# Rework of the PEER gate scatter: paired-token one-hot layout, Vector-engine products, and denser interleaving with the expert blocks

A Trainium2 kernel in Tile, reviewed for correctness before it was run.

## The reference

~~~python
import math
import jax, jax.numpy as jnp
from jax import lax
import numpy as np
D_MODEL = 2048
BATCH = 1
SEQ = 256
DEPTH = 1
HEAD_DIM = 128
ATTN_HEADS = 8
ATTN_KV_HEADS = 2
ATTN_GROUP = ATTN_HEADS // ATTN_KV_HEADS
WINDOW = 128
ATTN_BLOCK = 128
N_BUCKETS = 32
MAX_DISTANCE = 128
DN_HEADS = 8
DN_KEY_DIM = 128
DN_VAL_DIM = 128
CONV_WIDTH = 5
DN_CHUNK = 64
MIX_WIDTH = ATTN_HEADS * HEAD_DIM + DN_HEADS * DN_VAL_DIM
PEER_HEADS = 8
PEER_NKEYS = 128
PEER_EXPERTS = PEER_NKEYS * PEER_NKEYS
PEER_QDIM = 256
PEER_HALF = PEER_QDIM // 2
PEER_TOPK = 16
PEER_BLOCK = 128
DEEPNORM_ALPHA = (2.0 * DEPTH) ** 0.25
DEEPNORM_BETA = (8.0 * DEPTH) ** -0.25
LN_EPS = 1e-5
RMS_EPS = 1e-6
SPLIT_SIZES = (ATTN_HEADS * HEAD_DIM, ATTN_KV_HEADS * HEAD_DIM, ATTN_KV_HEADS * HEAD_DIM,
               DN_HEADS * DN_KEY_DIM, DN_HEADS * DN_KEY_DIM, DN_HEADS * DN_VAL_DIM, DN_HEADS * DN_VAL_DIM,
               2 * DN_HEADS, 2 * DN_HEADS)
IN_WIDTH = int(sum(SPLIT_SIZES))
SPLIT_POINTS = tuple(int(c) for c in np.cumsum(SPLIT_SIZES)[:-1])
CONV_CH = 2 * DN_HEADS * DN_KEY_DIM + DN_HEADS * DN_VAL_DIM
kernel_name = "hymba_swa_gdn_peer_deepnorm"
def _layer_norm(x, g, b):
    xf = x.astype(jnp.float32)
    mu = jnp.mean(xf, axis=-1, keepdims=True)
    var = jnp.mean(jnp.square(xf - mu), axis=-1, keepdims=True)
    return ((xf - mu) * lax.rsqrt(var + LN_EPS) * g.astype(jnp.float32) + b.astype(jnp.float32)).astype(x.dtype)
def _l2norm(t):
    return t * lax.rsqrt(jnp.sum(t * t, axis=-1, keepdims=True) + RMS_EPS)
def _t5_bucket(rel):
    nb = N_BUCKETS // 2
    max_exact = nb // 2
    ret = jnp.where(rel > 0, nb, 0)
    n = jnp.abs(rel)
    large = max_exact + (jnp.log(jnp.maximum(n, 1).astype(jnp.float32) / max_exact)
                         / math.log(MAX_DISTANCE / max_exact) * (nb - max_exact)).astype(jnp.int32)
    large = jnp.minimum(large, nb - 1)
    return ret + jnp.where(n < max_exact, n, large)
def _window_attention(q, k, v, sink, rel_bias):
    B, S = q.shape[0], q.shape[1]
    nb = S // ATTN_BLOCK
    qb = q.reshape(B, nb, ATTN_BLOCK, ATTN_KV_HEADS, ATTN_GROUP, HEAD_DIM)
    def band(t):
        tp = jnp.pad(t, ((0, 0), (ATTN_BLOCK, ATTN_BLOCK), (0, 0), (0, 0)))
        parts = [tp[:, o * ATTN_BLOCK: o * ATTN_BLOCK + S].reshape(B, nb, ATTN_BLOCK, ATTN_KV_HEADS, HEAD_DIM)
                 for o in range(3)]
        return jnp.concatenate(parts, axis=2)
    kb, vb = band(k), band(v)
    rel = jnp.arange(3 * ATTN_BLOCK)[None, :] - jnp.arange(ATTN_BLOCK)[:, None] - ATTN_BLOCK
    bias = rel_bias[_t5_bucket(rel)]
    bias = jnp.transpose(bias, (2, 0, 1)).reshape(ATTN_KV_HEADS, ATTN_GROUP, ATTN_BLOCK, 3 * ATTN_BLOCK)
    kpos = (jnp.arange(nb)[:, None] - 1) * ATTN_BLOCK + jnp.arange(3 * ATTN_BLOCK)[None, :]
    mask = (jnp.abs(rel) <= WINDOW)[None] & ((kpos >= 0) & (kpos < S))[:, None, :]
    s = (jnp.einsum('bnqhgd,bnkhd->bnhgqk', qb, kb).astype(jnp.float32) * (HEAD_DIM ** -0.5)
         + bias.astype(jnp.float32))
    s = jnp.where(mask[None, :, None, None], s, -jnp.inf)
    sk = sink.astype(jnp.float32).reshape(1, 1, ATTN_KV_HEADS, ATTN_GROUP, 1, 1)
    m = jnp.maximum(jnp.max(s, axis=-1, keepdims=True), sk)
    p = jnp.exp(s - m)
    den = jnp.sum(p, axis=-1, keepdims=True) + jnp.exp(sk - m)
    o = jnp.einsum('bnhgqk,bnkhd->bnqhgd', (p / den).astype(v.dtype), vb)
    return o.reshape(B, S, ATTN_HEADS * HEAD_DIM)
def _short_conv(x, w):
    pad = CONV_WIDTH // 2
    y = lax.conv_general_dilated(x, w[:, None, :].astype(x.dtype), window_strides=(1,),
                                 padding=((pad, pad),), dimension_numbers=('NWC', 'WIO', 'NWC'),
                                 feature_group_count=x.shape[-1])
    return jax.nn.silu(y)
def _chunk_gated_delta(q, k, v, g, beta):
    B, H, S, Dk = q.shape
    Dv = v.shape[-1]
    C = DN_CHUNK
    N = S // C
    chunks = lambda t: t.reshape((B, H, N, C) + t.shape[3:])
    q = chunks(q * (Dk ** -0.5))
    k = chunks(k)
    v = chunks(v)
    beta = chunks(beta)
    g = jnp.cumsum(chunks(g), axis=-1)
    incl = jnp.tril(jnp.ones((C, C), bool))
    strict = jnp.tril(jnp.ones((C, C), bool), -1)
    diff = g[..., :, None] - g[..., None, :]
    decay = jnp.where(incl, jnp.exp(jnp.where(incl, diff, 0.0)), 0.0)
    kb = k * beta[..., None]
    L = jnp.where(strict, jnp.einsum('bhnid,bhnjd->bhnij', kb, k) * decay, 0.0)
    eye = jnp.eye(C, dtype=L.dtype)
    T = lax.linalg.triangular_solve(L + eye, jnp.broadcast_to(eye, L.shape), left_side=True,
                                    lower=True, unit_diagonal=True)
    u = T @ (v * beta[..., None])
    w = T @ (kb * jnp.exp(g)[..., None])
    A = jnp.einsum('bhnid,bhnjd->bhnij', q, k) * decay
    qg = q * jnp.exp(g)[..., None]
    kd = k * jnp.exp(g[..., -1:] - g)[..., None]
    gl = jnp.exp(g[..., -1])
    def step(state, inp):
        qg_i, kd_i, u_i, w_i, A_i, gl_i = inp
        v_new = u_i - w_i @ state
        o = qg_i @ state + A_i @ v_new
        state = state * gl_i[..., None, None] + jnp.einsum('bhck,bhcv->bhkv', kd_i, v_new)
        return state, o
    xs = tuple(jnp.moveaxis(t, 2, 0) for t in (qg, kd, u, w, A, gl))
    _, o = lax.scan(step, jnp.zeros((B, H, Dk, Dv), q.dtype), xs)
    return jnp.moveaxis(o, 0, 2).reshape(B, H, S, Dv)
def _deltanet(dq, dk, dv, dz, dbeta, da, conv_w, a_log, dt_bias, norm_w):
    B, S = dq.shape[0], dq.shape[1]
    f32 = jnp.float32
    qkv = _short_conv(jnp.concatenate([dq, dk, dv], axis=-1), conv_w)
    q, k, v = jnp.split(qkv, [DN_HEADS * DN_KEY_DIM, 2 * DN_HEADS * DN_KEY_DIM], axis=-1)
    heads = lambda t, d: t.reshape(B, S, DN_HEADS, d).transpose(0, 2, 1, 3).astype(f32)
    q = _l2norm(heads(q, DN_KEY_DIM))
    k = _l2norm(heads(k, DN_KEY_DIM))
    v = heads(v, DN_VAL_DIM)
    beta = jax.nn.sigmoid(dbeta.astype(f32)).reshape(B, S, 2, DN_HEADS).transpose(2, 0, 3, 1)
    a = da.astype(f32).reshape(B, S, 2, DN_HEADS).transpose(2, 0, 3, 1)
    g = -jnp.exp(a_log.astype(f32))[:, None, :, None] * jax.nn.softplus(a + dt_bias.astype(f32)[:, None, :, None])
    o_fwd = _chunk_gated_delta(q, k, v, g[0], beta[0])
    flip = lambda t: jnp.flip(t, axis=2)
    o_bwd = flip(_chunk_gated_delta(flip(q), flip(k), flip(v), flip(g[1]), flip(beta[1])))
    o = (o_fwd + o_bwd).transpose(0, 2, 1, 3)
    o = o * lax.rsqrt(jnp.mean(o * o, axis=-1, keepdims=True) + RMS_EPS) * norm_w.astype(f32)
    z = dz.reshape(B, S, DN_HEADS, DN_VAL_DIM).astype(f32)
    return (o * jax.nn.silu(z)).reshape(B, S, DN_HEADS * DN_VAL_DIM).astype(dq.dtype)
def _peer(h, wq, keys, u, v):
    B, S, D = h.shape
    T = B * S
    t = h.reshape(T, D)
    q = (t @ wq).reshape(T, PEER_HEADS, 2, PEER_HALF)
    s = jnp.einsum('thpd,pkd->thpk', q, keys).astype(jnp.float32)
    sv, si = lax.top_k(s, PEER_TOPK)
    cand = (sv[:, :, 0, :, None] + sv[:, :, 1, None, :]).reshape(T, PEER_HEADS, PEER_TOPK * PEER_TOPK)
    cidx = (si[:, :, 0, :, None] * PEER_NKEYS + si[:, :, 1, None, :]).reshape(T, PEER_HEADS, PEER_TOPK * PEER_TOPK)
    top_s, top_c = lax.top_k(cand, PEER_TOPK)
    eidx = jnp.take_along_axis(cidx, top_c, axis=-1).reshape(T, PEER_HEADS * PEER_TOPK)
    gate = jax.nn.softmax(top_s, axis=-1).reshape(T, PEER_HEADS * PEER_TOPK).astype(h.dtype)
    nblk = T // PEER_BLOCK
    def block(args):
        tb, ib, gb = args
        act = jax.nn.gelu(jnp.einsum('tpd,td->tp', u[ib], tb), approximate=False)
        return jnp.einsum('tp,tpd->td', act * gb, v[ib])
    out = lax.map(block, (t.reshape(nblk, PEER_BLOCK, D),
                          eidx.reshape(nblk, PEER_BLOCK, PEER_HEADS * PEER_TOPK),
                          gate.reshape(nblk, PEER_BLOCK, PEER_HEADS * PEER_TOPK)))
    return out.reshape(B, S, D)
def _layer(x, w_in, conv_w, a_log, dt_bias, dn_norm_w, attn_sink, rel_bias, w_out,
           ln1_g, ln1_b, peer_wq, peer_keys, peer_u, peer_v, ln2_g, ln2_b):
    B, S = x.shape[0], x.shape[1]
    proj = x @ w_in
    aq, ak, av, dq, dk, dv, dz, dbeta, da = jnp.split(proj, SPLIT_POINTS, axis=-1)
    attn = _window_attention(aq.reshape(B, S, ATTN_HEADS, HEAD_DIM),
                             ak.reshape(B, S, ATTN_KV_HEADS, HEAD_DIM),
                             av.reshape(B, S, ATTN_KV_HEADS, HEAD_DIM), attn_sink, rel_bias)
    dn = _deltanet(dq, dk, dv, dz, dbeta, da, conv_w, a_log, dt_bias, dn_norm_w)
    mix = jnp.concatenate([attn, dn], axis=-1) @ w_out
    h = _layer_norm(DEEPNORM_ALPHA * x + mix, ln1_g, ln1_b)
    return _layer_norm(DEEPNORM_ALPHA * h + _peer(h, peer_wq, peer_keys, peer_u, peer_v), ln2_g, ln2_b)
def setup_inputs(seed: int = 0) -> dict:
    key = jax.random.key(seed)
    ks = jax.random.split(key, 17)
    f32 = jnp.float32
    nrm = lambda k, shape, scale: jax.random.normal(k, shape, f32) * scale
    x = nrm(ks[0], (BATCH, SEQ, D_MODEL), 1.0)
    w_in = nrm(ks[1], (DEPTH, D_MODEL, IN_WIDTH), D_MODEL ** -0.5)
    conv_w = nrm(ks[2], (DEPTH, CONV_WIDTH, CONV_CH), CONV_WIDTH ** -0.5)
    a_log = jnp.log(jax.random.uniform(ks[3], (DEPTH, 2, DN_HEADS), f32, 1.0, 16.0))
    dt = jnp.exp(jax.random.uniform(ks[4], (DEPTH, 2, DN_HEADS), f32, math.log(1e-3), math.log(1e-1)))
    dt_bias = dt + jnp.log(-jnp.expm1(-dt))
    dn_norm_w = 1.0 + nrm(ks[5], (DEPTH, DN_VAL_DIM), 0.02)
    attn_sink = nrm(ks[6], (DEPTH, ATTN_HEADS), 0.5)
    rel_bias = nrm(ks[7], (N_BUCKETS, ATTN_HEADS), 0.5)
    w_out = nrm(ks[8], (DEPTH, MIX_WIDTH, D_MODEL), MIX_WIDTH ** -0.5 * DEEPNORM_BETA)
    ln1_g = 1.0 + nrm(ks[9], (DEPTH, D_MODEL), 0.02)
    ln1_b = nrm(ks[10], (DEPTH, D_MODEL), 0.02)
    peer_wq = nrm(ks[11], (DEPTH, D_MODEL, PEER_HEADS * PEER_QDIM), D_MODEL ** -0.5)
    peer_keys = nrm(ks[12], (DEPTH, 2, PEER_NKEYS, PEER_HALF), PEER_HALF ** -0.5)
    peer_u = nrm(ks[13], (DEPTH, PEER_EXPERTS, D_MODEL), D_MODEL ** -0.5)
    peer_v = nrm(ks[14], (DEPTH, PEER_EXPERTS, D_MODEL), DEEPNORM_BETA * PEER_HEADS ** -0.5)
    ln2_g = 1.0 + nrm(ks[15], (DEPTH, D_MODEL), 0.02)
    ln2_b = nrm(ks[16], (DEPTH, D_MODEL), 0.02)
    return {"x": x, "w_in": w_in, "conv_w": conv_w, "a_log": a_log, "dt_bias": dt_bias,
            "dn_norm_w": dn_norm_w, "attn_sink": attn_sink, "rel_bias": rel_bias, "w_out": w_out,
            "ln1_g": ln1_g, "ln1_b": ln1_b, "peer_wq": peer_wq, "peer_keys": peer_keys,
            "peer_u": peer_u, "peer_v": peer_v, "ln2_g": ln2_g, "ln2_b": ln2_b}
def reference(x, w_in, conv_w, a_log, dt_bias, dn_norm_w, attn_sink, rel_bias, w_out,
              ln1_g, ln1_b, peer_wq, peer_keys, peer_u, peer_v, ln2_g, ln2_b):
    for l in range(DEPTH):
        x = _layer(x, w_in[l], conv_w[l], a_log[l], dt_bias[l], dn_norm_w[l], attn_sink[l], rel_bias,
                   w_out[l], ln1_g[l], ln1_b[l], peer_wq[l], peer_keys[l], peer_u[l], peer_v[l],
                   ln2_g[l], ln2_b[l])
    return x
_drawn_inputs = setup_inputs
def setup_inputs(seed=0):
    import zlib
    import numpy as np
    out = dict(_drawn_inputs(seed))
    spreads = {}
    factors = {'dn_norm_w': 7.108, 'attn_sink': 41.436, 'ln2_g': 7.541, 'ln2_b': 7.966, 'rel_bias': 4.424}
    for name, (base, spread) in spreads.items():
        noise = np.random.default_rng([zlib.crc32(name.encode()), seed]).standard_normal(out[name].shape)
        drawn = base * np.exp(spread * noise) if base else spread * noise
        out[name] = __import__('jax').numpy.asarray(drawn.astype(out[name].dtype))
    for name, factor in factors.items():
        out[name] = (out[name] * factor).astype(out[name].dtype)
    return out
~~~

## The kernel before

This version passed the check below.

Parts that the change does not touch are left out, as marked.

~~~python
from contextlib import ExitStack
import numpy as np
import concourse.bass as bass
from concourse import mybir
F32 = mybir.dt.float32
F32R = mybir.dt.float32r
BF16 = mybir.dt.bfloat16
F16 = mybir.dt.float16
U32 = mybir.dt.uint32
AF = mybir.ActivationFunctionType
ALU = mybir.AluOpType
AX = mybir.AxisListType
PSUM = bass.MemoryType.PSUM
DRAM = bass.MemoryType.DRAM
P = 128
T = 256
TB = 2
D = 2048
KT = 16
AH = 8
KVH = 2
DH = 8
ALPHA = 2.0 ** 0.25
LN_EPS = 1e-5
RMS_EPS = 1e-6
QK_SCALE = 128.0 ** -0.5
NEG = -1e30
GATE = 2.0 ** 14
NJ = 128
JH = 64
AHEAD = 200
ORDER = [0, 1, 4, 5, 2, 6, 7, 3]
LAST = {3: 0, 6: 4, 7: 7}
GROUP = 8
XP = [(0, 1), (1, 3), (4, 4), (8, 4), (12, 4)]
WAV = [(0, 1), (1, 3), (4, 3), (7, 3), (10, 3), (13, 3)]
WARM = 12
WARM1 = 10
UP = 2
DECAYS = {(1, 1): (2, 3), (2, 1): (3, 4), (3, 1): (4, 5), (3, 4): (5, 6), (4, 1): (6, 8)}
EXPS = {(2, 4): (2, 4), (4, 4): (4, 8)}
DEEP = 8
LATE = 4
HOLD = 4
HELD = 4
JS = [*range(JH, NJ), *range(JH)]
HF = NJ - HELD
CUTS = [[(0, 512, 0), (1024, 1536, 1), (512, 1024, 0), (1536, 2048, 1)],
        [(1664, 2048, 1), (0, 640, 0), (640, 1280, 0), (1280, 1664, 0)]]
def build(tc, a, dbg=None):
# ... lines 51 to 53 left out
    with ctx:
        base = ctx.enter_context(tc.tile_pool(name="base", bufs=1))
        stm = ctx.enter_context(tc.tile_pool(name="stm", bufs=2))
        sml = ctx.enter_context(tc.tile_pool(name="sml", bufs=2))
        psum = ctx.enter_context(tc.tile_pool(name="psum", bufs=4, space=PSUM))
        dram = ctx.enter_context(tc.tile_pool(name="dram", bufs=1, space=DRAM))
        def gps():
            t = psum.tile([P, 512], F32, tag="g", name="gps", bufs=2)
# ... lines 62 to 66 left out
        def cps():
            t = psum.tile([P, 512], F32, tag="c", name="cps", bufs=4)
            return t
        def sps():
            t = psum.tile([P, 512], F32, tag="s", name="sps", bufs=2)
# ... lines 72 to 76 left out
        def stream(src, w=512, into=None):
            n = src.shape[1]
            raw = stm.tile([P, 1024], F32, tag="raw", name="raw", bufs=3)
            nc.sync.dma_start(raw[:, :n], src)
            parts = []
            for c in range(0, n, w):
                if into:
                    hi, lo = (t[:, c // w] for t in into)
                else:
                    hi = depth[0].tile([P, 512], F32R, tag="hi", name="hi", bufs=depth[1])
                    lo = depth[0].tile([P, 512], F32R, tag="lo", name="lo", bufs=depth[1])
# ... lines 88 to 95 left out
        def stationary(src):
            for half in range(2):
                parts = stream(src[half])
                for k in range(8):
                    hi, lo = parts[k // 4]
                    c = slice(k % 4 * P, k % 4 * P + P)
                    yield half * 8 + k, hi[:, c], lo[:, c]
        def block(src, m2):
            ps = fps()
            for kt, hi, lo in stationary(src):
                big = lambda s, e: nc.tensor.matmul(ps, hi, m2[:, kt].rearrange("p a t -> p (a t)"), start=s, stop=e)
                small = lambda: nc.tensor.matmul(ps[:, :T], lo, m2[:, kt, 0], start=False, stop=False)
                if kt < KT - 1:
                    big(kt == 0, False)
# ... lines 110 to 123 left out
        def narrow(src, m2):
            gen = pieces(src, m2)
            while True:
                try:
                    next(gen)
                except StopIteration as e:
                    return e.value
        def w_out_mms(acc, parts, p, first, last, tbs=(0, 1)):
            for c, (hi, lo) in enumerate(parts):
                for tb in tbs:
                    r = slice(tb * P, tb * P + P)
                    for j, (n, w) in enumerate(((0, hi), (0, lo), (1, hi))):
                        nc.tensor.matmul(acc[tb], mix2[:, p * 2 + c, n, r], w, start=first and c + j == 0,
# ... lines 137 to 141 left out
        def gather(ps, out):
            tmp = uw.tile([P, T], F32, tag="tmp", name="tmp")
            nc.scalar.activation(tmp, ps[:, T:], AF.Copy)
            nc.vector.tensor_add(out, ps[:, :T], tmp)
        ident = base.tile([P, P], F32)
        nc.gpsimd.dma_start(ident, a["c_ident"])
        mhalf = base.tile([P, 4], F32)
        nc.vector.memset(mhalf, -0.5)
        def scales(st):
            mv = sml.tile([P, 2], F32, tag="mv", name="mv")
            nc.vector.bn_aggr(mv, st)
            ve = sml.tile([P, 1], F32, tag="ve", name="ve")
            nc.vector.tensor_scalar_add(ve, mv[:, 1:2], LN_EPS)
            rs = sml.tile([P, 1], F32, tag="rs", name="rs")
            nc.gpsimd.tensor_tensor(rs, ve, mhalf[:, :1], op=ALU.pow)
            nb = sml.tile([P, 1], F32, tag="nb", name="nb")
            nc.vector.scalar_tensor_tensor(nb, mv[:, 0:1], -1.0, rs, op0=ALU.mult, op1=ALU.mult)
            return rs, nb, mv[:, 0:1]
        mpool = ctx.enter_context(tc.tile_pool(name="mpool", bufs=1))
        x2 = mpool.tile([P, KT, 2, T], F32R, tag="m2", name="x2")
        hnat_d = dram.tile([T, D], F32)
        fd = dram.tile([AH, 511], F32)
        fw_d = dram.tile([AH, P, 512], F32)
        lsc = dram.tile([DH, 4, 4, 32, 32], F32)
        xsc = dram.tile([DH, 4, 4, 32, 32], F32)
        V = nc.vector
        G = nc.gpsimd
        with tc.tile_pool(name="mixp", bufs=1) as mixp:
            mix2 = mixp.tile([P, KT, 2, T], F32R)
            with tc.tile_pool(name="fc", bufs=1) as fc, tc.tile_pool(name="fw", bufs=2) as fw:
                def big(name):
                    t = fw.tile([P, 8, P], F32, tag="big", name=name, bufs=4)
# ... lines 174 to 181 left out
                rest = fw.tile([P, 512], BF16, tag="c2", name="rest", bufs=5)
# ... lines 183 to 186 left out
                avs = fc.tile([P, TB, KVH, P], F32)
                ba = fc.tile([P, TB, 32], F32)
# ... lines 189 to 191 left out
                for m, (k0, n) in enumerate(WAV):
# ... lines 193 to 197 left out
                    for k, (hi, lo) in enumerate(parts):
                        kt = k0 + k
                        c = slice(0, 288)
                        for tb in range(TB):
                            r = slice(tb * P, tb * P + P)
                            nc.tensor.matmul(pav[tb][:, :288], x2[:, kt, 0, r], hi[:, c], start=kt == 0, stop=False)
                            nc.tensor.matmul(pav[tb][:, :288], x2[:, kt, 0, r], lo[:, c], start=False, stop=False)
# ... lines 205 to 210 left out
                cst = fc.tile([P, 801], F32)
                nc.sync.dma_start(cst, a["consts"])
                sel = fc.tile([96, 32], BF16)
                nc.gpsimd.dma_start(sel, a["c_sel"])
                cut = np.cumsum([0, 16, 16, 2 * P, 120, 3 * P, 1, AH])
                part = [cst[:, i:j] for i, j in zip(cut[:-1], cut[1:])]
                dtb, nea, nw, sink = part[0], part[1], part[5], part[6]
                negm, lvl = (part[i].rearrange("p (n i) -> p n i", i=P) for i in (2, 4))
                tri = fw.tile([P, 2, P], F32, tag="c2", name="tri", bufs=5)
                nc.gpsimd.dma_start(tri, a["c_tri"])
                cw = part[3].rearrange("p (n i) -> p n i", i=5)
                ones = fw.tile([P, P], F32, tag="c2", name="ones", bufs=5)
                V.memset(ones, 1.0)
                relb = fc.tile([33, AH], F32)
                nc.gpsimd.dma_start(relb[:32], a["rel_bias"])
                V.memset(relb[32:33], NEG)
                def gt(name):
                    t = fc.tile([P, TB, 16], F32, name=name)
                    return t
                def gw(name):
                    t = fw.tile([P, TB, 16], F32, tag="t1", name=name, bufs=8)
                    return t
                b16 = lambda t: t[:, None, :].to_broadcast([P, TB, 16])
                beta = gt("beta")
                nc.scalar.activation(beta, ba[:, :, 0:16], AF.Exp, scale=-1.0)
# ... lines 236 to 258 left out
                at = fc.tile([P, DH, 4, P], F32)
                lm = fc.tile([P, DH, 4, P], F32)
                kqs = fc.tile([P, DH, TB, 2, P], F32)
                rvs = fc.tile([P, DH, TB, P], F32)
                brks = fc.tile([P, DH, TB, 2], F32)
                ris = fc.tile([P, DH, 2, TB], F32)
                rqs = fc.tile([P, DH, TB], F32)
                pads = []
                for i in range(2):
                    t = fc.tile([P, T + 4], F32, name=f"pad{i}")
# ... lines 269 to 271 left out
                def decay(h):
                    pd = cps()
                    for m in range(4):
                        r = h * 4 + m
                        nc.tensor.matmul(pd[:, m * P:m * P + P], sel[:, r:r + 1].to_broadcast([96, P]), grow,
                                         start=True, stop=True)
                    for tb in range(TB):
                        for d in range(2):
                            m = tb * 2 + d
                            col = gc[:, tb, d * 8 + h:d * 8 + h + 1]
                            V.scalar_tensor_tensor(at[:, h, m], pd[:, m * P:m * P + P], col, negm[:, d],
                                                   op0=ALU.subtract, op1=ALU.add)
                            if d:
                                V.scalar_tensor_tensor(lm[:, h, m], pd[:, m * P:m * P + P], col, negm[:, 0],
                                                       op0=ALU.subtract, op1=ALU.subtract)
                def decay_exp(h0, h1):
                    nc.scalar.activation(at[:, h0:h1], at[:, h0:h1], AF.Exp)
                    for h in range(h0, h1):
                        nc.scalar.activation(lm[:, h, 1::2], lm[:, h, 1::2], AF.Exp, scale=-1.0)
                split = lambda x: x.rearrange("p (b t) -> p b t", b=TB)
                m4 = lambda t: t.rearrange("p (b d) i -> p b d i", b=TB)
                def conv(i, h, out):
                    pad = pads[(h * 3 + i) % 2]
                    nc.scalar.activation(pad[:, 2:T + 2], narrow(a["wT"][10 + i * 8 + h], x2), AF.Copy)
                    ch = i * 8 + h
                    cv = fw.tile([P, T], F32, tag="t1", name="cv", bufs=8)
# ... lines 298 to 302 left out
                def prepare(h):
                    kq = kqs[:, h]
                    vt = fw.tile([P, TB, P], F32, tag="t1", name="vt", bufs=8)
# ... lines 306 to 311 left out
                    ss = fw.tile([P, 2, TB], F32, tag="ss", name="ss")
# ... lines 313 to 328 left out
                    rk = fw.tile([P, TB], F32, tag="rk", name="rk")
# ... lines 330 to 332 left out
                    brk = brks[:, h]
                    G.tensor_tensor(brk, beta[:, :, h::8], ri[:, 0, :, None].to_broadcast([P, TB, 2]), op=ALU.mult)
                    nbrk = fw.tile([P, TB, 2], F32, tag="nbrk", name="nbrk")
                    V.tensor_scalar_mul(nbrk, brk, -1.0)
# ... lines 337 to 343 left out
                    for tb in range(TB):
                        for d in range(2):
                            m = tb * 2 + d
                            V.scalar_tensor_tensor(lm[:, h, m], gr[:, tb, 0], nbrk[:, tb, d:d + 1],
                                                   lm[:, h, m] if d else at[:, h, m], op0=ALU.mult, op1=ALU.mult)
                    V.tensor_mul(m4(at[:, h]), gr[:, :, 1:2].to_broadcast([P, TB, 2, P]), m4(at[:, h]))
                    if h in LAST:
                        h0 = LAST[h]
                        for b in range(4):
                            r = slice(b * 32, b * 32 + 32)
                            nc.sync.dma_start(lsc[h0:h + 1, :, b].rearrange("h m r c -> r (h m) c"),
                                              lm[r, h0:h + 1, :, r].rearrange("r h m c -> r (h m) c"))
                def substitute(h0):
                    hs = slice(h0, h0 + GROUP)
                    n = GROUP * 16
                    rows = lambda t: t[:n].rearrange("p m i -> p (m i)")
                    lp = rows(big("lp")).rearrange("p (r c) -> p r c", c=32)
                    nc.sync.dma_start(lp, lsc[hs].rearrange("h m b r c -> (h m b) r c"))
# ... lines 362 to 367 left out
                    for i in range(1, 32):
                        tv = tm[:, :i * i].rearrange("p (c m) -> p c m", m=i)
                        V.tensor_mul(tv, xp[:, :i, :i].rearrange("p m c -> p c m"),
                                     lp[:, None, :i, i].to_broadcast([n, i, i]))
                        V.tensor_reduce(xp[:, i, :i], tv, axis=AX.X, op=ALU.add)
                        yield
                    nc.sync.dma_start(xsc[hs].rearrange("h m b r c -> (h m b) (r c)"), xf_)
                    for b in range(4):
                        r = slice(b * 32, b * 32 + 32)
                        nc.sync.dma_start(lm[r, hs, :, r].rearrange("r h m c -> r (h m) c"),
                                          xsc[hs, :, b].rearrange("h m r c -> r (h m) c"))
                    yield
                def chain(h):
                    kq, rv, brk = kqs[:, h], rvs[:, h], brks[:, h]
                    lt = lm[:, h]
                    flat = lambda t: t.rearrange("p m i -> p (m i)")
                    quad = lambda t: t.rearrange("p (m i) -> p m i", m=4)
                    def flip(x):
                        pt = cps()
# ... lines 387 to 389 left out
                    def off(x, li):
# ... lines 391 to 393 left out
                        pm = fw.tile([P, 4, P], F32, tag="c2", name="pm", bufs=5)
                        V.tensor_mul(pm, quad(pp), lvl[:, li:li + 1].to_broadcast([P, 4, P]))
                        return pm
                    x0 = big("x0")
                    G.tensor_tensor(x0[:, :4], lt, lvl[:, 2:3].to_broadcast([P, 4, P]), op=ALU.mult)
                    yield
                    pm = off(x0, 0)
                    flip(x0)
                    kd = fw.tile([P, 2, P], F32, tag="t1", name="kd", bufs=8)
                    rb = fw.tile([P, TB, P], F32, tag="t1", name="rb", bufs=8)
                    nb = fw.tile([P, 1], F32, tag="nb", name="nb")
# ... lines 405 to 431 left out
                    vn = fw.tile([P, 4, P], F32, tag="c2", name="vn", bufs=5)
# ... lines 433 to 441 left out
                    st = fw.tile([P, 2, P], F32, tag="t1", name="st", bufs=8)
# ... lines 443 to 449 left out
                    ob = fw.tile([P, TB, P], F32, tag="t1", name="ob", bufs=8)
# ... lines 451 to 453 left out
                    for tb in range(TB):
                        d = 1 - tb
                        nc.scalar.activation(ob[:, tb], pkq[:, tb, 1], AF.Copy,
                                             scale=eg[:, tb, d * 8 + h:d * 8 + h + 1])
                    yield
# ... lines 459 to 464 left out
                    s3 = fw.tile([P, TB], F32, tag="s3", name="s3")
                    for tb in range(TB):
                        po = cps()
                        for d in (tb, 1 - tb):
                            m = tb * 2 + d
                            nc.tensor.matmul(po[:, :P], at[:, h, m], vn[:, m], start=d == tb, stop=d != tb)
                        V.tensor_add(ob[:, tb], po[:, :P], ob[:, tb])
                        nc.scalar.activation(po[:, P:2 * P], ob[:, tb], AF.Square, accum_out=s3[:, tb:tb + 1])
                    yield
                    G.tensor_tensor(s3, s3, ris[:, h, 1], op=ALU.mult)
# ... lines 475 to 477 left out
                    for tb in range(TB):
                        nc.scalar.activation(rv[:, tb], ob[:, tb], AF.Copy, scale=s3[:, tb:tb + 1])
                    yield
                    yield
                    finish(h)
                    yield
                def gate_block(h):
                    zt = fw.tile([P, T], F32, tag="zt", name="zt")
# ... lines 486 to 488 left out
                def finish(h):
                    zt = fw.tile([P, T], F32, tag="zt", name="zt")
# ... lines 491 to 497 left out
                ka = fc.tile([P, KVH, T], F32)
                def key_block(kv):
                    nc.scalar.activation(ka[:, kv], narrow(a["wT"][8 + kv], x2), AF.Copy)
                def bias_table():
                    oneh = big("oneh").rearrange("p m i -> p (m i)")[:33, :511]
                    nc.gpsimd.dma_start(oneh, a["c_bucket"])
                    pf = cps()
                    nc.tensor.matmul(pf[:AH, :511], relb, oneh, start=True, stop=True)
                    fsb = big("fsb").rearrange("p m i -> p (m i)")[:AH, :511]
                    V.tensor_copy(fsb, pf[:AH, :511])
                    nc.gpsimd.dma_start(fd, fsb)
                    nc.gpsimd.dma_start(fw_d[:, :, :511], bass.AP(tensor=fd.tensor, offset=fd.offset,
                                                                  ap=[[511, AH], [0, P], [1, 511]]))
                def query_block(h):
                    qa = fw.tile([P, T], F32, tag="qa", name="qa")
# ... lines 513 to 516 left out
                def attend(h, qa):
                    bias = fw.tile([P, 384], F32, tag="bias", name="bias")
                    nc.gpsimd.dma_start(bias, bass.AP(tensor=fw_d.tensor, offset=fw_d.offset + h * P * 512 + 127,
                                                      ap=[[511, P], [1, 384]]))
                    kv = h // 4
# ... lines 522 to 525 left out
                    sc = fw.tile([P, TB, T], F32, tag="sc", name="sc")
# ... lines 527 to 530 left out
                    mx = fw.tile([P, TB], F32, tag="mx", name="mx")
                    V.reduce_max(mx, sc, axis=AX.X)
                    V.tensor_scalar(mx, mx, sink[:, h:h + 1], -1.0, op0=ALU.max, op1=ALU.mult)
                    den = fw.tile([P, TB], F32, tag="den", name="den")
# ... lines 535 to 537 left out
                    es = fw.tile([P, TB], F32, tag="es", name="es")
# ... lines 539 to 549 left out
                    pt = fw.tile([P, 2, T], F32, tag="pt", name="pt", bufs=1)
# ... lines 551 to 558 left out
                def pump(gen, n):
                    for _ in range(n):
                        next(gen, None)
                turn[0] = True
                preps = [prepare(h) for h in range(DH)]
                next(preps[0])
                pg = cps()
                pgc = pg[:, :32].rearrange("p (t h) -> p t h", t=TB)
                pgl = pg[:, 32:64].rearrange("p (t h) -> p t h", t=TB)
                for tb in range(TB):
                    for d in range(2):
# ... lines 570 to 574 left out
                gr3 = fw.tile([P, 3, DH, 4], BF16, tag="c2", name="gr3", bufs=5)
                identb = fw.tile([P, P], BF16, tag="c2", name="identb", bufs=5)
                G.tensor_copy(identb, ident)
                gm = gc.rearrange("p b (d h) -> p h b d", d=2)
                gq = fw.tile([P, TB, 16], F32, tag="c2", name="gq", bufs=5)
# ... lines 580 to 586 left out
                grow = fc.tile([96, P], BF16)
# ... lines 588 to 599 left out
                for h in range(DH + 1):
                    for n, i in enumerate((h, h, h - 1, h - 1, h)):
                        if 0 <= i < DH and (h or n):
                            next(preps[i], None)
                        if (h, n) in DECAYS:
                            for hh in range(*DECAYS[h, n]):
# ... lines 606 to 624 left out
                def attention():
                    qa = yield from query_block(0)
                    for h in range(AH):
                        gen = attend(h, qa)
                        next(gen)
                        yield
                        if h + 1 < AH:
# ... lines 632 to 647 left out
            with tc.tile_pool(name="lnp", bufs=1) as lnp:
                hx = lnp.tile([P, TB, D], F32)
                nc.gpsimd.dma_start(hx, a["x"].rearrange("(b p) d -> p b d", p=P))
                gb1 = lnp.tile([P, 2, KT], F32)
                nc.gpsimd.dma_start(gb1, a["ln1_gb"])
                hl = [lnp.tile([P, KT, 512], F32R, name=f"hl{n}") for n in range(2)]
                accs += [[cps(), cps()], [cps(), cps()], [sps(), sps()]]
                st = [lnp.tile([P, 4, 6], F32, name=f"st{tb}") for tb in range(TB)]
                h2 = mpool.tile([P, KT, 2, T], F32R, tag="m2", name="h2")
                def drain(tb, q):
                    c = slice(q * 512, q * 512 + 512)
                    V.scalar_tensor_tensor(hx[:, tb, c], hx[:, tb, c], ALPHA, accs[q][tb], op0=ALU.mult, op1=ALU.add)
                    V.bn_stats(st[tb][:, q], hx[:, tb, c])
# ... lines 661 to 665 left out
                def norm1(tb):
# ... lines 667 to 672 left out
                    for q in range(4):
# ... lines 674 to 679 left out
                        ht = lnp.tile([P, 4, P], F32, tag="ht", name="ht", bufs=2)
                        for k in range(4):
                            kt = q * 4 + k
                            V.tensor_scalar(ht[:, k], pv4[:, k], gb1[:, 0, kt:kt + 1], gb1[:, 1, kt:kt + 1],
                                            op0=ALU.mult, op1=ALU.add)
                        o = lambda s: h2[:, q * 4:q * 4 + 4, s, tb * P:tb * P + P]
                        nc.scalar.activation(o(0), ht, AF.Copy)
                        V.tensor_sub(o(1), ht, o(0).bitcast(F32))
                    nc.gpsimd.dma_start(hnat_d[tb * P:tb * P + P], hx[:, tb])
                for _ in w_out_quarter(1, accs[1]):
                    pass
                drains(0)
                held = {}
                for n, _ in enumerate(w_out_quarter(2, accs[2])):
                    if n >= 8 - HOLD:
                        held[ORDER[len(held)]] = hold(ORDER[len(held)])
                drains(1)
                for tb in range(TB):
                    for n, p in enumerate(ORDER):
                        if p not in held:
                            held[p] = hold(p)
                        w_out_mms(accs[3], held[p], p, n == 0, n == 7, (tb,))
                    if tb == 0:
                        drains(2)
                    drain(tb, 3)
                    norm1(tb)
        show("hnat", hnat_d)
        up = ctx.enter_context(tc.tile_pool(name="up", bufs=1))
        slots = [up.tile([P, JH, T], F32, name="slots0")]
        slot = lambda j: slots[j // JH][:, j % JH]
        iota = up.tile([P, P], F16)
        nc.gpsimd.dma_start(iota, a["c_iota"])
        it = up.tile([P, T], F16)
        jt = up.tile([P, T], F16)
        gp = up.tile([P, T, 2], F16)
        iota16 = iota[:, None, :16].to_broadcast([P, 16, 16])
        rctx = ExitStack()
        deep = rctx.enter_context(tc.tile_pool(name="deep", bufs=1))
        uw = rctx.enter_context(tc.tile_pool(name="uwr", bufs=2))
        rt = rctx.enter_context(tc.tile_pool(name="rt", bufs=2))
        keys = rt.tile([P, 2, P], F32, tag="keys", name="keys", bufs=1)
        nc.gpsimd.dma_start(keys, a["keysT"])
        rout = [[rt.tile([P, 8, 16], F32, tag=f"r{n}{tb}", name="rout", bufs=1) for n in "ijg"] for tb in range(TB)]
        scs = {}
        def q_block(h, part):
            qt = rt.tile([P, T], F32, tag="qt", name="qt", bufs=3)
            gather(block(a["wq"][h * 2 + part], h2), qt)
            return h, part, qt
        def score(h, part, qt):
            if part == 0:
                scs[h] = [cps(), None]
            pss = scs[h][0]
            for tb in range(TB):
                nc.tensor.matmul(pss[:, (tb * 2 + part) * P:(tb * 2 + part + 1) * P], qt[:, tb * P:tb * P + P],
                                 keys[:, part], start=True, stop=True)
            if part == 1:
                sc = rt.tile([P, TB, 2, P], F32, tag="sc", name="sc", bufs=8)
                nc.scalar.activation(sc.rearrange("p a b c -> p (a b c)"), pss, AF.Copy)
                scs[h][1] = sc
# ... lines 739 to 744 left out
        def route(h):
            sc = scs[h][1]
            for tb in range(TB):
                sv = rt.tile([P, 2, 16], F32, tag="sv", name="sv")
                si = rt.tile([P, 2, 16], U32, tag="si", name="si")
                w = rt.tile([P, 256], F32, tag="w", name="w")
# ... lines 751 to 753 left out
                cd = rt.tile([P, 16, 16], F32, tag="cd", name="cd")
                V.tensor_add(cd, sv[:, 0, :, None].to_broadcast([P, 16, 16]),
                             sv[:, 1, None, :].to_broadcast([P, 16, 16]))
                ti = rt.tile([P, 3, 16], U32, tag="ti", name="ti")
                top16(cd.rearrange("p a b -> p (a b)"), rout[tb][2][:, h], ti[:, 0], w)
                V.tensor_single_scalar(ti[:, 1], ti[:, 0], 4, op=ALU.logical_shift_right)
                V.tensor_single_scalar(ti[:, 2], ti[:, 0], 15, op=ALU.bitwise_and)
                ab = rt.tile([P, 2, 16], F16, tag="ab", name="ab")
                V.tensor_copy(ab, ti[:, 1:3])
                sf = rt.tile([P, 2, 16], F16, tag="sf", name="sf")
                V.tensor_copy(sf, si)
                yield
                oh = rt.tile([P, 2, 16, 16], F16, tag="oh", name="oh")
                for part in range(2):
                    V.tensor_tensor(oh[:, part], ab[:, part, :, None].to_broadcast([P, 16, 16]), iota16,
                                    op=ALU.is_equal)
                    V.tensor_tensor(oh[:, part], oh[:, part], sf[:, part, None, :].to_broadcast([P, 16, 16]),
                                    op=ALU.mult)
                    V.tensor_reduce(rout[tb][part][:, h], oh[:, part], axis=AX.X, op=ALU.add)
                yield
        def gates(tb):
            gv = rout[tb][2]
            b8 = lambda x: x.to_broadcast([P, 8, 16])
            top = rt.tile([P, 8, 1], F32, tag="top", name="top")
            V.tensor_copy(top, gv[:, :, 0:1])
            V.tensor_tensor(gv, gv, b8(top), op=ALU.subtract)
            nc.scalar.activation(gv, gv, AF.Exp)
            sm = rt.tile([P, 8], F32, tag="sm", name="sm")
            V.tensor_reduce(sm, gv, axis=AX.X, op=ALU.add)
            V.reciprocal(sm, sm)
            V.tensor_tensor(gv, gv, b8(sm[:, :, None]), op=ALU.mult)
            show(f"ri{tb}", rout[tb][0])
            show(f"rj{tb}", rout[tb][1])
            show(f"rg{tb}", gv)
            pr = cps()
            for n in range(3):
                nc.tensor.transpose(pr[:, n * P:n * P + P], rout[tb][n].rearrange("p h s -> p (h s)"), ident)
            r = slice(tb * P, tb * P + P)
            V.tensor_copy(it[:, r], pr[:, 0:P])
            V.tensor_copy(jt[:, r], pr[:, P:2 * P])
            pg = pr[:, 2 * P:3 * P]
            V.tensor_scalar_mul(gp[:, r, 0], pg, GATE)
            V.scalar_tensor_tensor(gp[:, r, 1], pg, GATE, gp[:, r, 0], op0=ALU.mult, op1=ALU.subtract)
        def spread(stage):
            j0 = JH if stage else 0
            for t0 in range(0, T, 8):
                pgm = cps()
                for u0 in range(t0, t0 + 8, 4):
                    ts = slice(u0, u0 + 4)
                    oa = uw.tile([P, 4, P], F16, tag="oa", name="oa")
                    V.tensor_tensor(oa, iota[:, None, :].to_broadcast([P, 4, P]),
                                    it[:, ts, None].to_broadcast([P, 4, P]), op=ALU.is_equal)
                    ob = uw.tile([P, 4, JH], F16, tag="obb", name="obb")
                    V.tensor_tensor(ob, iota[:, None, j0:j0 + JH].to_broadcast([P, 4, JH]),
                                    jt[:, ts, None].to_broadcast([P, 4, JH]), op=ALU.is_equal)
                    gb = uw.tile([P, 4, 2, JH], F16, tag="gb", name="gb")
                    for n in range(2):
                        nc.gpsimd.tensor_tensor(gb[:, :, n], ob, gp[:, ts, n:n + 1].to_broadcast([P, 4, JH]),
                                                op=ALU.mult)
                    for t in range(4):
                        o = (u0 - t0 + t) * JH
                        for n in range(2):
                            nc.tensor.matmul(pgm[:, o:o + JH], oa[:, t], gb[:, t, n], start=n == 0, stop=n == 1)
                dst = slots[stage][:, :, t0:t0 + 8].rearrange("p j t -> p t j")
                pvw = pgm.rearrange("p (t j) -> p t j", t=8)
                if stage:
                    V.tensor_scalar_mul(dst, pvw, 1 / GATE)
                else:
                    V.scalar_tensor_tensor(dst, pvw, 1 / GATE, dst, op0=ALU.mult, op1=ALU.mult)
                yield
        def u_block(j):
            ps = block(a["u"][j], h2)
            act = uw.tile([P, T], F32, tag="act", name="act")
            gather(ps, act)
            if j < JH:
                nc.scalar.activation(slot(j), act, AF.Gelu)
            else:
                nc.scalar.activation(act, act, AF.Gelu)
                nc.gpsimd.tensor_tensor(slot(j), slot(j), act, op=ALU.mult)
        def blocks():
            last = None
            for h in range(8):
                for part in range(2):
                    q = q_block(h, part)
                    if last:
                        score(*last)
                    last = q
                    yield
            for j in range(NJ):
                u_block(j)
                if j == 0:
                    score(*last)
                done[0] = j + 1
                yield
        done = [0]
        turn[:] = True, 0
        share[0] = 256
        work = blocks()
        next(work), next(work), next(work)
        depth[:] = deep, DEEP
        for h in range(8):
            for n, _ in enumerate(route(h)):
                if n != 3:
                    next(work)
        for tb in range(TB):
            gates(tb)
            next(work)
        rctx.close()
        depth[:] = stm, 4
        vw = ctx.enter_context(tc.tile_pool(name="vw", bufs=2))
        sctx = ExitStack()
        sp2 = sctx.enter_context(tc.tile_pool(name="sp2", bufs=1))
        uctx = ExitStack()
        uw = uctx.enter_context(tc.tile_pool(name="uw", bufs=2))
        slots.append(sp2.tile([P, JH, T], F32, name="slots1"))
        share[0] = 0
        for _ in spread(1):
            next(work)
        while done[0] < JH:
            next(work)
        for _ in spread(0):
            next(work, None)
        for _ in work:
            pass
        show("slots0", slots[0])
        show("slots1", slots[1])
        uctx.close()
        tail = mpool.tile([P, 4, D], F32, tag="m2", name="tail")
        share[0] = 0
        acc = [[gps(), gps(), sps(), sps()], [cps() for _ in range(4)]]
        st = [vw.tile([P, 4, 6], F32, name=f"st{tb}", bufs=1) for tb in range(TB)]
        def weights(j, wh, wl):
            nc.scalar.activation(wh, slot(j), AF.Copy)
            nc.vector.tensor_sub(wl, slot(j), wh.bitcast(F32))
            return wh, wl
        def v_mms(j, n, tb, w, m, last=False):
            r = slice(tb * P, tb * P + P)
            for i, (x, y) in enumerate(((0, 0), (0, 1), (1, 0))):
                nc.tensor.matmul(acc[tb][n], w[x][:, r], m[y], start=j == JS[0] and i == 0,
                                 stop=last and i == 2)
        def held_part(j, half):
            n = JS.index(j) - HF
            return stream(a["v"][j, half], into=[hv[:, n, half * 2:half * 2 + 2, k] for k in range(2)])
        def load_tail():
            for _ in range(8):
                yield
            for k in range(2):
                for n in range(2):
                    nc.sync.dma_start(tail[:, n], hnat_d[n * P:n * P + P]) if k == 0 else None
                    yield
                for n in range(2, 4):
                    nc.sync.dma_start(tail[:, n], row(a["ln2" if k else "ln1"][n - 2]))
                    yield
                if k == 0:
                    for n, op in ((2, ALU.mult), (3, ALU.add)):
                        for c in range(0, D, 1024):
                            nc.gpsimd.tensor_tensor(tail[:, 0:2, c:c + 1024], tail[:, 0:2, c:c + 1024],
                                                    tail[:, n:n + 1, c:c + 1024].to_broadcast([P, TB, 1024]), op=op)
                    for _ in range(16):
                        yield
# ... lines 914 to 916 left out
        for nj, j in enumerate(JS[:HF]):
            if nj == JH:
                sctx.close()
                hp = ctx.enter_context(tc.tile_pool(name="hp", bufs=1))
                hv = hp.tile([P, HELD, 4, 2, 512], F32R)
                ht = hp.tile([P, HELD, 2, T], F32R)
            w = weights(j, vw.tile([P, T], F32R, tag="wh", name="wh"), vw.tile([P, T], F32R, tag="wl", name="wl"))
            parts = stream(a["v"][j, 0]) + stream(a["v"][j, 1])
            for n in range(4):
                for tb in range(TB):
                    v_mms(j, n, tb, w, parts[n])
            next(tails, None)
            back = HF - 1 - nj
            if back % 3 == 0 and back // 3 < 2 * HELD:
# ... lines 931 to 935 left out
        def finish_columns(tb, c0, c1, rs, nb, pool):
            y = tail[:, tb, c0:c1]
            g, b = tail[:, 2, c0:c1], tail[:, 3, c0:c1]
            if pool:
                nc.scalar.activation(y, y, AF.Identity, scale=rs, bias=nb[0])
                nc.gpsimd.tensor_tensor(y, y, g, op=ALU.mult)
                nc.gpsimd.tensor_tensor(y, y, b, op=ALU.add)
            else:
                V.scalar_tensor_tensor(y, y, nb[1], g, op0=ALU.subtract, op1=ALU.mult)
                V.scalar_tensor_tensor(y, y, rs, b, op0=ALU.mult, op1=ALU.add)
            (nc.scalar if tb and pool else nc.sync).dma_start(a["out"][tb * P:tb * P + P, c0:c1], y)
# ... lines 947 to 956 left out
def _masks():
    i = np.arange(P)
    r, c = i[:, None], i[None, :]
    f = np.float32
    tri = np.stack([r <= c, r >= c], 1).astype(f)
# ... lines 962 to 979 left out
def layout(inputs):
# ... lines 981 to 984 left out
    tri, neg, lvl = _masks()
    row = lambda t: np.broadcast_to(t.reshape(1, -1), (P, t.size))
    consts = [row(i["dt_bias"]), row(i["a_log"]), neg,
              i["conv_w"][0].reshape(5, 24, P).transpose(2, 1, 0), lvl, i["dn_norm_w"], row(i["attn_sink"])]
    r = {
# ... lines 990 to 1007 left out
        "c_sel": np.tile(np.eye(32, dtype=np.float32), (3, 1)).astype(ml_dtypes.bfloat16),
        "c_iota": np.tile(np.arange(P, dtype=np.float32), (P, 1)).astype(np.float16),
    }
    return {k: np.ascontiguousarray(v) for k, v in r.items()}
def kernel(**inputs):
# ... lines 1013 to 1017 left out
    a = {k: nc.dram_tensor(k, v.shape, mybir.dt.from_np(v.dtype), kind="ExternalInput").ap()
         for k, v in arrays.items()}
    a["out"] = nc.dram_tensor("out", (T, D), F32, kind="ExternalOutput").ap()
# ... lines 1021 to 1025 left out
~~~

## The change

The change speeds up `spread`, which turns each token's routed expert indices and gates into dense gate tables through one-hot matmuls. Eight tokens are now handled by one set of Vector instructions. Token pairs sit innermost, so every fp16 operand has a unit-step run of two, with a doubled iota `twin` as the constant side. The gate products move from GpSimd to the Vector engine, and `gp` is stored as two contiguous planes. The callers emit two `u` blocks per `spread` step so that the tensor engine has more work to overlap.

~~~diff
--- before.py
+++ after.py
@@ -710,9 +710,11 @@
         iota = up.tile([P, P], F16)
         nc.gpsimd.dma_start(iota, a["c_iota"])
         it = up.tile([P, T], F16)
         jt = up.tile([P, T], F16)
-        gp = up.tile([P, T, 2], F16)
+        gp = up.tile([P, 2, T], F16)
+        twin = up.tile([P, P, 2], F16)
+        V.tensor_copy(twin, iota[:, :, None].to_broadcast([P, P, 2]))
         iota16 = iota[:, None, :16].to_broadcast([P, 16, 16])
         rctx = ExitStack()
         deep = rctx.enter_context(tc.tile_pool(name="deep", bufs=1))
         uw = rctx.enter_context(tc.tile_pool(name="uwr", bufs=2))
@@ -791,32 +793,30 @@
             r = slice(tb * P, tb * P + P)
             V.tensor_copy(it[:, r], pr[:, 0:P])
             V.tensor_copy(jt[:, r], pr[:, P:2 * P])
             pg = pr[:, 2 * P:3 * P]
-            V.tensor_scalar_mul(gp[:, r, 0], pg, GATE)
-            V.scalar_tensor_tensor(gp[:, r, 1], pg, GATE, gp[:, r, 0], op0=ALU.mult, op1=ALU.subtract)
+            V.tensor_scalar_mul(gp[:, 0, r], pg, GATE)
+            V.scalar_tensor_tensor(gp[:, 1, r], pg, GATE, gp[:, 0, r], op0=ALU.mult, op1=ALU.subtract)
         def spread(stage):
             j0 = JH if stage else 0
             for t0 in range(0, T, 8):
                 pgm = cps()
-                for u0 in range(t0, t0 + 8, 4):
-                    ts = slice(u0, u0 + 4)
-                    oa = uw.tile([P, 4, P], F16, tag="oa", name="oa")
-                    V.tensor_tensor(oa, iota[:, None, :].to_broadcast([P, 4, P]),
-                                    it[:, ts, None].to_broadcast([P, 4, P]), op=ALU.is_equal)
-                    ob = uw.tile([P, 4, JH], F16, tag="obb", name="obb")
-                    V.tensor_tensor(ob, iota[:, None, j0:j0 + JH].to_broadcast([P, 4, JH]),
-                                    jt[:, ts, None].to_broadcast([P, 4, JH]), op=ALU.is_equal)
-                    gb = uw.tile([P, 4, 2, JH], F16, tag="gb", name="gb")
+                pair = lambda x, n: x.rearrange("p (g u) -> p g u", u=2)[:, :, None, :].to_broadcast([P, 4, n, 2])
+                ts = slice(t0, t0 + 8)
+                oa = uw.tile([P, 4, P, 2], F16, tag="oa", name="oa", bufs=1)
+                V.tensor_tensor(oa, twin[:, None].to_broadcast([P, 4, P, 2]), pair(it[:, ts], P), op=ALU.is_equal)
+                ob = uw.tile([P, 4, JH, 2], F16, tag="obb", name="obb")
+                V.tensor_tensor(ob, twin[:, None, j0:j0 + JH].to_broadcast([P, 4, JH, 2]), pair(jt[:, ts], JH),
+                                op=ALU.is_equal)
+                gb = uw.tile([P, 2, 4, JH, 2], F16, tag="gb", name="gb")
+                for n in range(2):
+                    V.tensor_tensor(gb[:, n], ob, pair(gp[:, n, ts], JH), op=ALU.mult)
+                for t in range(8):
                     for n in range(2):
-                        nc.gpsimd.tensor_tensor(gb[:, :, n], ob, gp[:, ts, n:n + 1].to_broadcast([P, 4, JH]),
-                                                op=ALU.mult)
-                    for t in range(4):
-                        o = (u0 - t0 + t) * JH
-                        for n in range(2):
-                            nc.tensor.matmul(pgm[:, o:o + JH], oa[:, t], gb[:, t, n], start=n == 0, stop=n == 1)
-                dst = slots[stage][:, :, t0:t0 + 8].rearrange("p j t -> p t j")
-                pvw = pgm.rearrange("p (t j) -> p t j", t=8)
+                        nc.tensor.matmul(pgm[:, t * JH:t * JH + JH], oa[:, t // 2, :, t % 2],
+                                         gb[:, n, t // 2, :, t % 2], start=n == 0, stop=n == 1)
+                dst = slots[stage][:, :, t0:t0 + 8]
+                pvw = pgm.rearrange("p (t j) -> p j t", t=8)
                 if stage:
                     V.tensor_scalar_mul(dst, pvw, 1 / GATE)
                 else:
                     V.scalar_tensor_tensor(dst, pvw, 1 / GATE, dst, op0=ALU.mult, op1=ALU.mult)
@@ -867,12 +867,15 @@
         uw = uctx.enter_context(tc.tile_pool(name="uw", bufs=2))
         slots.append(sp2.tile([P, JH, T], F32, name="slots1"))
         share[0] = 0
         for _ in spread(1):
-            next(work)
+            for _ in range(2):
+                if done[0] < JH:
+                    next(work)
         while done[0] < JH:
             next(work)
         for _ in spread(0):
+            next(work, None)
             next(work, None)
         for _ in work:
             pass
         show("slots0", slots[0])
~~~

## The check

The check is the build for the chip, then a run in the instruction-level simulator with its race detector on. The run must end, and the outputs must be finite and agree with the reference within bounds. The ways it can end:

A. it passes
B. a data race: two accesses to the same memory (SBUF, PSUM or DRAM) that nothing orders, a PSUM bank conflict among them
C. a semaphore race: a wait that different increments can meet, or an increment or clear that is not ordered with a wait and can change what the wait sees
D. deadlock or hang: instructions wait on each other for ever, whether the build finds the cycle, the simulator stops, or the run times out
E. NaN or inf turns up in an output or on the way
F. wrong values: finite, but they differ from the reference by more than the check allows
G. a read of memory that was never written or still holds another tile's data, or an access out of bounds
H. the build refuses the kernel: no space, an operand or instruction that the hardware rules do not allow, or a check of the builder such as low-precision accumulation
I. the chip stops the program with an error

## The review, before the run

**SBUF space (least trusted).** `twin` adds 512 B per partition.
- In `uw`, `oa` becomes 2048 B at `bufs=1`, the same total as before. `obb` goes from 2×512 to 2×1024 and `gb` from 2×1024 to 2×2048, so `uw` grows from 9216 to 12288 B.
- The peak is during `spread`, with small tiles padded to 32 B:
  - base 544, stm 28672 (raw 3×4096, hi and lo 4×2048 each), sml 256, mpool 32768
  - up 68352, vw 4288, `slots1` 65536, uw 12288
- The sum is 212704. The Trainium skill's SBUF page gives 224 KiB less a 16 KiB descriptor scratch, which is about 208 KiB. Roughly 100 B remain.
- A second `oa` buffer would not fit, which explains its `bufs=1`. The stm figure assumes that the depth set in the elided lines is no larger than the later `stm, 4`.
- The routing phase (`deep`, `uwr`, `rt`) sums to about 198.4 kB. The `hp` phase sums to about 208.6 kB. Both fit.

**Single `oa` buffer.** Trip k+1 writes `oa` only after the sixteen matmuls of trip k. Those need `gb` and `pgm` of trip k, both of which precede that write in the code. The wait points backwards, so there is no cycle.

**Indexing.** `pair` maps local token 2g+u to `[g, :, u]`.
- `oa[g,i,u]` compares `twin[i,u] = i` with `it[t0+2g+u]`.
- `ob` uses `twin[:, None, j0:j0 + JH]`, so j is offset by `j0` as before.
- The matmul reads `oa[:, t // 2, :, t % 2]` and `gb[:, n, t // 2, :, t % 2]`, the same token on both sides.
- `gp[:, n, ts]` matches the new writes `gp[:, 0, r]` and `gp[:, 1, r]`. No reader of the old layout remains.

**Access patterns.** The widest operand is `[2,4],[0,n],[1,2]`, three free dimensions. The earlier kernel already passes such an operand in `gr[:, :, 1:2].to_broadcast([P, TB, 2, P])`. The matmul operands step two fp16 elements and start at even byte offsets, so they are element aligned. A stationary operand with a step other than one already occurs in `sel[:, r:r + 1].to_broadcast([96, P])`.

**PSUM.** Eight groups of 64 columns fill the 512-column bank. Each group runs n=0 with start and n=1 with stop before the next begins. A later start clears written-bits in the bank but leaves finished data. The order is the same as before. The evacuation reads `"p (t j) -> p j t"` into `slots[stage][:, :, t0:t0 + 8]`; both are `[P, 64, 8]`. Thirty-two trips write all of `slots1`. The same-position in-place multiply for stage 0 is unchanged in meaning.

**Emission order.** During `spread(1)`, `if done[0] < JH` stops the generator at 64 blocks. No `u_block(j)` with j ≥ 64 reads `slots1` before it is filled. The `while` loop still guarantees that all 64 lower blocks are emitted before `spread(0)` multiplies `slots[0]`. The doubled `next(work, None)` there touches only the upper half and tolerates exhaustion. The final loop drains any rest.

**Ordering across engines.** `twin` is written by Vector after the `iota` DMA, and Tile tracks that dependency. The products moving to Vector remove a cross-engine step. All Vector inputs start at partition 0.

**Numerics.** The iota values and indices are integers below 128, exact in fp16. Multiplying a 0/1 value by `gp` is exact. The two-term gate split and the `1 / GATE` scaling are unchanged. No new low-precision accumulation is introduced.

**Uninitialised reads.** `oa`, `ob`, `gb` and `twin` are written in full before use.

Chances: A 84, B 1, C 1, D 3, E 1, F 2, G 1, H 6, I 1.

Forecast: A

## The result

The version passed the check. It also gave the right result on a Trainium2 chip.

## An earlier try

An earlier version of this change read memory that it had not written, or went out of bounds:

~~~text
RuntimeError: Attempt to read data for sbuf tensor slots1_9597 (id: 1571) accessed memory that's potentially conflicting with
  - hi_9554 (line 86, 
~~~

From that version to this one:

~~~diff
--- before.py
+++ after.py
@@ -862,21 +862,21 @@
         depth[:] = stm, 4
         vw = ctx.enter_context(tc.tile_pool(name="vw", bufs=2))
         sctx = ExitStack()
         sp2 = sctx.enter_context(tc.tile_pool(name="sp2", bufs=1))
         uctx = ExitStack()
         uw = uctx.enter_context(tc.tile_pool(name="uw", bufs=2))
         slots.append(sp2.tile([P, JH, T], F32, name="slots1"))
         share[0] = 0
         for _ in spread(1):
-            next(work)
-            if done[0] < JH:
-                next(work)
+            for _ in range(2):
+                if done[0] < JH:
+                    next(work)
         while done[0] < JH:
             next(work)
         for _ in spread(0):
             next(work, None)
             next(work, None)
         for _ in work:
             pass
         show("slots0", slots[0])
         show("slots1", slots[1])
~~~

## Which parts matter

Each of these was run through the same check:

- the change without its part at lines 795 to 796 (from `V.tensor_scalar_mul(gp[:, r, 0], pg, GATE)`) of the kernel before: was refused by the build ("IndexError: slice (Some(0), Some(128), None) for dimension 1 is out of range [0, 2] for [128, 2, 256] /   line 1025, in kernel: build(tc, a) /   line 859, in build: gates(tb)")
- the change without its part at lines 801 to 818 (from `for u0 in range(t0, t0 + 8, 4):`) of the kernel before: was refused by the build ("IndexError: slice (Some(0), Some(4), None) for dimension 1 is out of range [0, 2] for [128, 2, 256] /   line 1027, in kernel: build(tc, a) /   line 872, in build: for _ in spread(1):")

## Why

**Emission order decides, and the earlier try shows it.** `u_block(j)` for j ≥ 64 runs `nc.gpsimd.tensor_tensor(slot(j), slot(j), act, op=ALU.mult)`, which reads all 256 columns of one row of `slots1`. `spread(1)` fills eight columns per trip, so the row is complete only after 32 trips.

The count can be followed from the yields printed. There are three early `next(work)` calls, three for each of eight `route(h)` and two after `gates`: 29 in all, unless elided lines yield more. Sixteen are query blocks, so on this count `done[0]` is 13 when `spread(1)` starts; further yields in elided lines would move the trips named below earlier.

In the kernel before, 32 single steps end at 45, below 64. With two steps per trip, `done[0]` is 63 after trip 25. In the earlier try, trip 26 reaches 64 and its guard stops the second call. Trip 27's first call had no guard and emitted `u_block(64)` with 27 × 8 = 216 columns written.

The simulator named `slots1_9597` as conflicting with `hi_9554`. That fits `sp2` taking space that held a `hi` tile, perhaps from the closed `deep` pool; the truncated message does not say which. Each later trip would also have overwritten the product in its eight columns by its plain write of `dst`.

The final form tests `if done[0] < JH:` before each call. No block beyond 63 is emitted during `spread(1)`, and `while done[0] < JH:` makes sure that 64 are emitted before `spread(0)` multiplies the Gelu values in `slots[0]`; on this count it finds them already emitted. `spread(0)` then makes 64 calls for the 64 upper blocks, all reading a filled `slots1`.

**The `gp` layout moves as one.** Allocation, writer and reader all use `[P, 2, T]`. Without the new writer, the build stops in `gates(tb)` on a slice of 128 in a dimension of 2. Without the new reader, it stops in `spread(1)` on a slice of 4. A half-done change is refused because the two dimensions differ in size.

**Token pairing.** `pair` sends token 2g+u to `[g, :, u]`, and the matmuls take `oa[:, t // 2, :, t % 2]` and `gb[:, n, t // 2, :, t % 2]`. Swapping quotient and remainder on one side would pair different tokens for t = 1 and 2 and index past the dimension of 2 from t = 4 on (not run).

**One PSUM bank, eight groups.** The Trainium skill's PSUM page says that a starting matmul clears written-bits over the bank but not the data. The loop keeps `for n in range(2):` inside `for t in range(8):`, so each group finishes before the next starts. With the loops exchanged, later starts would clear earlier groups' bits, and the second gate term would overwrite the first for most tokens (not run).

**Buffers.** `oa` has one buffer, and its next write waits for the matmuls of the previous trip. Those matmuls precede it in the code and need only tiles written before it, so no cycle forms. Dependency tracking orders the two.

**Not settled.** That the build accepted the kernel shows that memory sufficed; the review's margin of roughly 100 B and its claim that a second `oa` would not fit were not run. The effects of `twin` and of the move of products to the Vector engine were not isolated. No speed was shown.

## On a chip

This version also gave the right result on a Trainium2 chip, so the simulator pass did not stand alone. One point it helps with is that odd tokens' matmul operands start two bytes past a 4-byte boundary: the Trainium skill's SBUF page allows any multiple of the element size, but its listed alignment measurements cover VectorE, GpSimd, ScalarE and DMA, not matmul operands. Nothing shown says how often the chip run was repeated, so an effect that depends on timing is not excluded.

## The review in hindsight

The forecast was right. The step that decided it is "During `spread(1)`, `if done[0] < JH` stops the generator at 64 blocks", followed by the check that no block from 64 up reads `slots1` before it is filled. The earlier try failed at that point, with one of the two calls unguarded.

The review gave "least trusted" to SBUF space, where its own sum left roughly 100 B, and treated emission order in a short paragraph further down, without counting `done[0]`. A count from the visible yields (13 at entry, two per trip) shows that the limit of 64 is met at trip 26 of 32, so the guard is really used. In the kernel before, the same count ends at 45 and no guard was needed. The index and PSUM checks were sound and followed the code line by line.

## What to carry to other kernels

When a change doubles how often a generator is advanced between other steps, recount where it stands at each trip, and put the limit test before every single advance that could cross the limit. A consumer that was out of reach at the old rate can come within reach of a buffer only partly filled. When a tile's dimensions are reordered, find the allocation, every writer and every reader. Here the build refused a half-done reorder because the sizes differed; nothing shown covers two dimensions of equal size.
